# A change to a kernel

A Trainium2 kernel in Tile for eight cores. Each change is traced through the code before it is run; then its result is given, and at the end why.

## The inputs

From the reference program:

~~~python
D_MODEL = 1024
BATCH = 1
SEQ = 1024
DEPTH = 1
GRID_W = 64
CTX_LEN = 256
HEAD_DIM = 64
NA_HEADS = 8
NA_WIDTH = NA_HEADS * HEAD_DIM
NA_WIN_H = 8
NA_WIN_W = 16
HY_WIDTH = D_MODEL // 2
HY_ORDER = 2
HY_SHORT = 3
HY_EMB = 33
HY_BANDS = (HY_EMB - 1) // 2
HY_FFN = 64
HY_FAST_DECAY = 0.3
HY_SLOW_DECAY = 1.5
HY_TARGET = 1e-2
HY_FILTER_SCALE = 0.008
HY_PROJ = (HY_ORDER + 1) * HY_WIDTH
FFN_HIDDEN = -(-(8 * D_MODEL) // (3 * 256)) * 256
N_MOD = 6
ROPE_THETA = 10000.0
RMS_EPS = 1e-6
NEG_INF = -1e30
IN_SPLITS = (NA_WIDTH, 2 * NA_WIDTH, 3 * NA_WIDTH, 3 * NA_WIDTH + HY_WIDTH,
             3 * NA_WIDTH + 2 * HY_WIDTH, 3 * NA_WIDTH + HY_PROJ, 3 * NA_WIDTH + HY_PROJ + D_MODEL)
IN_WIDTH = 3 * NA_WIDTH + HY_PROJ + 2 * D_MODEL
kernel_name = 'hybrid_na_hyena_dit_block'
_drawn_inputs = setup_float32
def setup_float32(seed: int = 0) -> dict:
    key = jax.random.key(0)
    ks = jax.random.split(key, 32)
    f32 = jnp.float32
    def nrm(k, shape, scale):
        return jax.random.normal(k, shape, f32) * scale
    return {
        'x': nrm(ks[0], (BATCH, SEQ, D_MODEL), 1.0),
        'c': nrm(ks[1], (BATCH, D_MODEL), 1.0),
        'ctx': nrm(ks[2], (BATCH, CTX_LEN, D_MODEL), 1.0),
        'c_ctx': nrm(ks[3], (D_MODEL,), 1.0),
        'w_ada': nrm(ks[4], (DEPTH, D_MODEL, N_MOD * D_MODEL), D_MODEL ** -0.5),
        'b_ada': nrm(ks[5], (DEPTH, N_MOD * D_MODEL), 0.02),
        'norm1_g': 1.0 + nrm(ks[6], (DEPTH, D_MODEL), 0.02),
        'norm2_g': 1.0 + nrm(ks[7], (DEPTH, D_MODEL), 0.02),
        'w_in': nrm(ks[8], (DEPTH, D_MODEL, IN_WIDTH), D_MODEL ** -0.5),
        'na_rpb': nrm(ks[9], (DEPTH, NA_HEADS, 2 * NA_WIN_H - 1, 2 * NA_WIN_W - 1), 0.1),
        'hy_conv_w': nrm(ks[10], (DEPTH, HY_SHORT, HY_PROJ), HY_SHORT ** -0.5),
        'hy_conv_b': nrm(ks[11], (DEPTH, HY_PROJ), 0.02),
        'hy_ffn_w1': nrm(ks[12], (DEPTH, HY_EMB, HY_FFN), HY_EMB ** -0.5),
        'hy_ffn_b1': nrm(ks[13], (DEPTH, HY_FFN), 0.1),
        'hy_ffn_w2': nrm(ks[14], (DEPTH, HY_FFN, HY_FFN), HY_FFN ** -0.5),
        'hy_ffn_b2': nrm(ks[15], (DEPTH, HY_FFN), 0.1),
        'hy_sin_freq': 1.0 + nrm(ks[16], (DEPTH, HY_FFN), 0.05),
        'hy_ffn_w3': nrm(ks[17], (DEPTH, HY_FFN, 2 * HY_ORDER * HY_WIDTH), HY_FILTER_SCALE),
        'hy_bias': nrm(ks[18], (DEPTH, HY_ORDER, HY_WIDTH), 0.2),
        'w_na_o': nrm(ks[19], (DEPTH, NA_WIDTH, D_MODEL), NA_WIDTH ** -0.5),
        'w_hy_o': nrm(ks[20], (DEPTH, HY_WIDTH, D_MODEL), HY_WIDTH ** -0.5),
        'w_out': nrm(ks[21], (DEPTH, D_MODEL, D_MODEL), D_MODEL ** -0.5),
        'ffn_w1': nrm(ks[22], (DEPTH, D_MODEL, FFN_HIDDEN), D_MODEL ** -0.5),
        'ffn_w3': nrm(ks[23], (DEPTH, D_MODEL, FFN_HIDDEN), D_MODEL ** -0.5),
        'ffn_w2': nrm(ks[24], (DEPTH, FFN_HIDDEN, D_MODEL), FFN_HIDDEN ** -0.5),
        'final_g': 1.0 + nrm(ks[25], (D_MODEL,), 0.02),
    }
def setup_float32(seed=0):
    import zlib
    import numpy as np
    out = dict(_drawn_inputs(seed))
    spreads = {}
    factors = {'norm1_g': 3.081, 'norm2_g': 6.051, 'na_rpb': 8.0, 'final_g': 2.835}
    for name, (base, spread) in spreads.items():
        noise = np.random.default_rng([zlib.crc32(name.encode()), seed]).standard_normal(out[name].shape)
        drawn = base * np.exp(spread * noise) if base else spread * noise
        out[name] = __import__('jax').numpy.asarray(drawn.astype(out[name].dtype))
    for name, factor in factors.items():
        out[name] = (out[name] * factor).astype(out[name].dtype)
    return out
def setup_inputs():
    return {k: jnp.asarray(v).astype(jnp.bfloat16) for k, v in setup_float32(0).items()}
~~~

## The kernel

This version passes the check below. Parts that the changes do not touch are left out, as marked.

~~~python
import math
# ... lines 2 to 7 stand in the diff
ACT = mybir.ActivationFunctionType
ALU = mybir.AluOpType
AX = mybir.AxisListType
NEG = -1e30
GROUPS = [list(range(8))]
COLWIN = (0, 8, 24, 32)
def input_shard_spec():
# ... lines 15 to 20 stand in the diff
def _constants():
    out = {}
    ident = np.eye(128, dtype=np.float32)
    selqI = np.zeros((128, 64), np.float32)
    selqP = np.zeros((128, 64), np.float32)
    selkI = np.zeros((128, 64), np.float32)
# ... lines 27 to 39 left out
    rows, cols = t // 64, t % 64
# ... lines 41 to 63 left out
    L = 1024
    tl = np.linspace(0.0, 1.0, L)
# ... lines 66 to 85 left out
    ff = np.stack([blk(np.cos(we)), blk(np.sin(we)), blk(np.cos(wo)), blk(np.sin(wo))], 1)
# ... lines 87 to 90 left out
def kernel(tc, ins, outs):
    nc = tc.nc
    out = outs[0]
    C = {k: nc.inline_tensor(v, name="cst_" + k) for k, v in _constants().items()}
    pid = nc.sync.partition_id()
    from contextlib import ExitStack
    W = {k: ins[k] for k in ins}
    w_in = W["w_in"][0].rearrange("(k p) n -> p k n", p=128)
    w_ada = W["w_ada"][0].rearrange("(k p) n -> p k n", p=128)
    es = ExitStack()
    per = es.enter_context(tc.sbuf_pool(name="per", bufs=1))
    wt = es.enter_context(tc.sbuf_pool(name="wt", bufs=15))
    def wslot(shape, name, dt=BF):
        return wt.tile(shape, dt, name=name, tag="w")
# ... lines 105 to 172 stand in the diff
        nc.sync.dma_start(out=w3b[64 * g:64 * g + 64], in_=w3d[:, :, bass.ds(pid * 64, 64)])
# ... lines 174 to 191 stand in the diff
    nc.sync.dma_start(out=k_aug[64:80, :], in_=C["aug"][:, 1024:2048])
# ... lines 193 to 210 stand in the diff
            d0 = 4 if half == 0 else 0
            src = bass.AP(t1d.tensor, (16 * b + 15) * 736 + d0 * 32, [[32, 8], [-736, 16], [1, 384]])
# ... lines 213 to 246 stand in the diff
        u = P([128, 512], F32, "su", sA)
        nc.vector.tensor_scalar(u[:], ps[:, 0:512], frq[:, 0:1], frq[:, 1 + i:2 + i], ALU.mult, ALU.add)
        r = P([128, 512], F32, "sr", sA)
        nc.vector.tensor_scalar(r[:], u[:], MAGIC, MAGIC, ALU.add, ALU.subtract)
        nc.vector.tensor_tensor(out=u[:], in0=u[:], in1=r[:], op=ALU.subtract)
        h = P([128, 512], BF, name, sA)
        nc.scalar.activation(h[:], u[:], ACT.Sin, scale=SC)
        return h
    p1 = M()
    nc.tensor.matmul(p1[:], w1f[:], zt[:], start=True, stop=True)
# ... lines 257 to 261 left out
    for tl in range(8):
        par, b = tl // 4, tl % 4
        hf = b // 2
        lo = 256 * (b % 2)
        lhs = hid2[64 * hf:64 * hf + 64, lo:lo + 256].rearrange("h (p two) -> h p two", two=2)[:, :, par]
        ph = M([128, 256])
        nc.tensor.matmul(ph[:, 0:256], lhs, w3b[64 * hf:64 * hf + 64].rearrange("h a c -> h (a c)"), start=True, stop=True)
        nc.vector.tensor_tensor(
            out=hd[:, tl], in0=ph[:, 0:256].rearrange("p (a c) -> p a c", a=4),
            in1=decay[:, tl, :].unsqueeze(1).to_broadcast([128, 4, 64]), op=ALU.mult)
    nc.vector.memset(hd[0:1, 0, 2:4, :], 0.0)
    hybs = P([1, 128], F32, "hybs", sA)
    nc.vector.tensor_scalar(hybs[:], hyb[:], 1.0 / 1024, None, ALU.mult)
    nc.vector.tensor_tensor(out=hd[0:1, 0, 0:2, :], in0=hd[0:1, 0, 0:2, :], in1=hybs[:].rearrange("p (a c) -> p a c", a=2), op=ALU.add)
    hs = P([128, 8, 128], BF, "hs", sA)
    hm = P([128, 8, 128], BF, "hm", sA)
# ... lines 278 to 364 stand in the diff
        nc.sync.dma_start(out=t_[:], in_=w_in[:, :, 3072 + 512 * g:3584 + 512 * g])
        gw.append(t_)
    wo = []
    for g in range(2):
        t_ = wslot([128, 8, 512], "wo")
        nc.sync.dma_start(out=t_[0:64], in_=W["w_na_o"][0].rearrange("(h p) n -> p h n", p=64)[:, :, 512 * g:512 * g + 512])
        nc.sync.dma_start(out=t_[64:128], in_=W["w_hy_o"][0].rearrange("(h p) n -> p h n", p=64)[:, :, 512 * g:512 * g + 512])
        wo.append(t_)
    wout = []
    for g in range(2):
# ... lines 375 to 428 stand in the diff
            pr = M([64, 512])
            nc.tensor.matmul(pr[:], sI, qkc[:, tk], start=True, stop=False)
            nc.tensor.matmul(pr[:], sP, qks[:, tk], start=False, stop=True)
            if sI is selqI:
                nc.scalar.copy(dst[0:64, tk].rearrange("d (b r c) -> d r b c", b=4, r=8), pr[:].rearrange("d (r b c) -> d r b c", b=4, r=8)[:, ::-1])
# ... lines 434 to 444 stand in the diff
    vc = P([128, 2, 64], BF, "vc", sA)
    pkc = M([64, 256])
    for k in range(8):
        nc.tensor.matmul(pkc[:, 0:256], wq[:, k, 64:128], hcT[:, k, :], start=(k == 0), stop=(k == 7))
    nc.scalar.copy(kc[:], pkc[:, 0:256])
# ... lines 450 to 456 stand in the diff
        fw = P([128, 4, 4, 64], BF, "fw", sA)
        for jj in range(2):
            pf = M([128, 2, 4, 64])
            for j2 in range(2):
                j = 2 * jj + j2
                for kind in range(4):
                    par = kind // 2
                    for b in range(4):
                        nc.tensor.matmul(pf[:, j2, kind, :], ff[kind][:, b, 128 * j:128 * j + 128], zin(par * 4 + b), start=(b == 0), stop=(b == 3))
            nc.scalar.copy(fw[:, :, 2 * jj:2 * jj + 2, :], pf[:].rearrange("p j k c -> p k j c"))
        nc.vector.tensor_tensor(out=U[:, 0], in0=fw[:, 0:2], in1=fw[:, 2:4], op=ALU.add)
        nc.vector.tensor_tensor(out=U[:, 1], in0=fw[:, 0:2], in1=fw[:, 2:4], op=ALU.subtract)
        Uf = U[:].rearrange("p s k j c -> p s k (j c)")
        PC = P([128, 2, 2, 256], BF, "PC", sA)
        PS = P([128, 2, 2, 256], BF, "PS", sA)
        Kf = KK[:, o].rearrange("p k s j c -> p k s (j c)")
        nc.vector.tensor_tensor(out=PC[:], in0=Uf, in1=Kf[:, 0].unsqueeze(2).to_broadcast([128, 2, 2, 256]), op=ALU.mult)
        nc.vector.tensor_tensor(out=PS[:], in0=Uf, in1=Kf[:, 1].unsqueeze(2).to_broadcast([128, 2, 2, 256]), op=ALU.mult)
        Y = P([128, 2, 2, 256], BF, "Y", sA)
        nc.vector.tensor_tensor(out=Y[:, :, 0, :], in0=PC[:, :, 0, :], in1=PS[:, :, 1, :], op=ALU.subtract)
        nc.vector.tensor_tensor(out=Y[:, :, 1, :], in0=PS[:, :, 0, :], in1=PC[:, :, 1, :], op=ALU.add)
        Z = P([128, 2, 2, 4, 64], BF, "Z", sA)
        Zf = Z[:].rearrange("p s k j c -> p s k (j c)")
        nc.vector.tensor_tensor(out=Zf[:, 0], in0=Y[:, 0], in1=Y[:, 1], op=ALU.add)
        nc.vector.tensor_tensor(out=Zf[:, 1], in0=Y[:, 0], in1=Y[:, 1], op=ALU.subtract)
        py = M([128, 8, 64])
        for par in range(2):
            for b in range(4):
                n = 0
                for k in range(2):
                    mat = fi[:, k] if par == 0 else ff[2 + k]
                    for j in range(4):
# ... lines 489 to 497 stand in the diff
        def qv(t_, n):
            return t_[0:n, 128 * tile_:128 * tile_ + 128]
        S = psS.tile([128, 1024], F32, name="S", tag="S")
        kv = k_aug[:, :].rearrange("d (r c) -> d r c", c=64)[:, 4 * half:4 * half + 12, COLWIN[cb]:COLWIN[cb] + 32]
        nc.tensor.matmul(S[:, 0:384], qv(q_aug, 80), kv, start=True, stop=False)
        nc.tensor.matmul(S[:, 0:384], ident, Bt[:, tile_, :], start=False, stop=True)
        nc.tensor.matmul(S[:, 384:512], qv(qraw, 64), kc[:, 0:128], start=True, stop=True)
        nc.tensor.matmul(S[:, 512:640], qv(qraw, 64), kc[:, 128:256], start=True, stop=True)
        nm = sA.tile([128, 1], F32, name="nm", tag="nm", bufs=3)
        nc.vector.tensor_reduce(out=nm[:], in_=S[:, 0:640], axis=AX.X, op=ALU.max, negate=True)
        Pt = sA.tile([128, 640], BF, name="Pt", tag="Pt", bufs=2)
# ... lines 509 to 513 left out
        pT = M([128, 5, 128], BF)
# ... lines 515 to 522 left out
        for i in range(5):
            lhs = Vw[:, cb * 4 + half + i, :] if i < 3 else vc[:, i - 3, :]
            nc.tensor.matmul(po[:, 0:128], lhs, PT[:, i, :], start=(i == 0), stop=(i == 4))
        dst = yT[:, 0, :].rearrange("d (r c) -> d r c", c=64)[:, 8 * half:8 * half + 8, 16 * cb:16 * cb + 16]
        nc.scalar.copy(dst, po[:, 0:128].rearrange("d (r c) -> d r c", c=16)[:, ::-1])
    for tile_ in range(8):
        attn_tile(tile_)
    yR = P([128, 8, 128], BF, "yR")
    yv = yT[:].rearrange("d a (s t) -> d a s t", s=8)
    with tc.collective(replica_groups=GROUPS, shared_outs=[yR[:]], sems=1) as cc:
        inc = cc.remote_dma_broadcast_einops(yR[0:64], yv[:, 0], remote_sem=cc.sems[0], rearrange="R P S F -> S P R F")
# ... lines 534 to 540 stand in the diff
    yhv = yT[:, 1, :].rearrange("d (b p two) -> d two b p", two=2, p=128)
    for par in range(2):
        eng = nc.vector.tensor_copy if par else nc.scalar.copy
        eng(yhv[:, par], pyt[:, 4 * par:4 * par + 4, :])
    with tc.collective(replica_groups=GROUPS, shared_outs=[yR[:]], sems=1) as cc:
        inc = cc.remote_dma_broadcast_einops(yR[64:128], yv[:, 1], remote_sem=cc.sems[0], rearrange="R P S F -> S P R F")
        cc.wait_inc(cc.sems[0], inc, acquire=[yR[64:128]])
    xoT = P([128, 8, 128], BF, "xoT")
    px = M([128, 8, 128], BF)
    for k in range(8):
        nc.tensor.transpose(px[:, k, :], xo[:, 128 * k:128 * k + 128], ident)
# ... lines 552 to 563 left out
    sB = s2.enter_context(tc.sbuf_pool(name="sB", bufs=1, reuse_waits="tile"))
    psB = s2.enter_context(tc.psum_pool(name="psB", bufs=8))
    def B(shape=(128, 512), dt=F32, name="B"):
        return psB.tile(list(shape), dt, name=name, tag="B")
# ... lines 568 to 586 left out
    for g in range(2):
        pa = B([128, 4, 128])
        pb = B([128, 4, 128])
        for c in range(4):
            for i in range(8):
                nc.tensor.matmul(pa[:, c, :], wo[g][0:64, i, 128 * c:128 * c + 128], yR[0:64, i, :], start=(i == 0), stop=(i == 7))
            for i in range(8):
                nc.tensor.matmul(pb[:, c, :], wo[g][64:128, i, 128 * c:128 * c + 128], yR[64:128, i, :], start=(i == 0), stop=(i == 7))
        ma = sB.tile([128, 4, 128], BF, name="ma", tag="ma", bufs=2)
        mb = sB.tile([128, 4, 128], BF, name="mb", tag="mb", bufs=2)
        nc.vector.tensor_tensor(out=ma[:], in0=pa[:], in1=sg[:, 4 * g:4 * g + 4, :], op=ALU.mult)
        nc.vector.tensor_tensor(out=mb[:], in0=pb[:], in1=sg[:, 8 + 4 * g:12 + 4 * g, :], op=ALU.mult)
# ... lines 599 to 628 stand in the diff
        sl = slice(4 * hh, 4 * hh + 4)
        nc.vector.tensor_tensor(out=x1n[:, sl, :], in0=x1T[:, sl, :], in1=prb[:, 0:128].unsqueeze(1).to_broadcast([128, 4, 128]), op=ALU.mult)
        for c in range(4 * hh, 4 * hh + 4):
            if c % 2:
                nc.scalar.activation(h2T[:, c, :], x1n[:, c, :], ACT.Identity, bias=modd[:, 1, c:c + 1], scale=a2[:, c:c + 1])
            else:
                nc.vector.tensor_scalar(h2T[:, c, :], x1n[:, c, :], a2[:, c:c + 1], modd[:, 1, c:c + 1], ALU.mult, ALU.add)
    hidT = P([128, 22, 128], BF, "hidT", sB)
    for g in range(6):
        nb = 4 if g < 5 else 2
        pu = B([128, nb, 128])
# ... lines 640 to 651 left out
    for c in range(8):
        po = B([128, 128])
        for h in range(22):
            nc.tensor.matmul(po[:, 0:128], w2c[h // 4][:, h % 4, 128 * c:128 * c + 128], hidT[:, h, :], start=(h == 0), stop=(h == 21))
        nc.vector.scalar_tensor_tensor(x2T[:, c, :], po[:, 0:128], modd[:, 3, c:c + 1], x1T[:, c, :], ALU.mult, ALU.add)
        nc.scalar.activation(sq2[:, c, :], x2T[:, c, :], ACT.Square)
        nc.tensor.transpose(ptk[c // 4][:, c % 4, :], x2T[:, c, :], idf[:])
    for c in range(8):
        nc.tensor.matmul(pst2[:, 0:1], sq2[:, c, :], oneb[:], start=(c == 0), stop=(c == 7))
    rs3 = rstd_of(pst2, "n3")
# ... lines 662 to 671 stand in the diff
~~~

## The check

Each version is built for the chip and then run in the instruction-level simulator with its race detector on. The run must end, and the outputs must be finite and agree with the reference within bounds. A version can fail by a data race, a semaphore race, a deadlock, NaN or inf, wrong values, a read of memory that it has not written, or a refusal by the build. The simulator fills memory that was never written with NaN and refuses most reads of bytes that still belong to an earlier tile. Tile gives a tile its slot at its first write; tiles of one tag take their slots in the order in which the code first writes them, while other ready work may be reordered; a deadlock over slots is found when the kernel is built.

## Change 1, to the kernel above

~~~diff
--- before.py
+++ after.py
@@ -2,6 +2,7 @@
 import numpy as np
 import ml_dtypes
 import concourse.bass as bass
+from concourse.libnrt import PhysicalAddress, get_dma_mask_from_physical, logical_to_physical_core_id
 from concourse import mybir
 F32 = mybir.dt.float32
 BF = mybir.dt.bfloat16
@@ -15,6 +16,8 @@
     return {
         "na_rpb": (None, ("core_a", "core_b", "hbm"), None, None),
         "hy_bias": (None, None, ("core_a", "core_b", "hbm")),
+        "w_ada": (None, None, ("core_a", "core_b", "hbm")),
+        "b_ada": (None, ("core_a", "core_b", "hbm")),
     }
 def _bf(a):
     return np.ascontiguousarray(np.asarray(a, np.float32)).astype(ml_dtypes.bfloat16)
@@ -105,68 +108,58 @@
     dr = es.enter_context(tc.tile_pool(name="dr", bufs=1, space=bass.MemoryType.DRAM))
     def P(shape, dt, name, pool=per, **k):
         return pool.tile(shape, dt, name=name, **k)
+    s1 = ExitStack()
+    sL0 = ExitStack()
+    sA = sL0.enter_context(tc.sbuf_pool(name="sE", bufs=1))
+    rows = P([48, 128], BF, "rows")
+    nc.gpsimd.memset(rows[:], 0.0)
+    nc.scalar.dma_start(out=rows[0:8, :], in_=W["c"][0].rearrange("(k p) -> k p", p=128))
+    nc.scalar.dma_start(out=rows[8:16, :], in_=W["c_ctx"].rearrange("(k p) -> k p", p=128))
     sel = P([128, 384], BF, "sel")
     nc.sync.dma_start(out=sel[:], in_=C["sel"][:, :])
+    wads = []
+    for h in range(2):
+        wads.append(wslot([128, 4, 768], "wad"))
+        nc.sync.dma_start(out=wads[h][:], in_=w_ada[:, 4 * h:4 * h + 4, :])
+    nc.scalar.dma_start(out=rows[16:24, :], in_=W["norm1_g"][0].rearrange("(k p) -> k p", p=128))
+    nc.scalar.dma_start(out=rows[24:32, :], in_=W["norm2_g"][0].rearrange("(k p) -> k p", p=128))
     ident = sel[:, 0:128]
     selqI, selqP = sel[:, 128:192], sel[:, 192:256]
     selkI, selkP = sel[:, 256:320], sel[:, 320:384]
-    rows = P([48, 128], BF, "rows")
-    nc.gpsimd.memset(rows[:], 0.0)
-    nc.gpsimd.dma_start(out=rows[0:8, :], in_=W["c"][0].rearrange("(k p) -> k p", p=128))
-    nc.gpsimd.dma_start(out=rows[8:16, :], in_=W["c_ctx"].rearrange("(k p) -> k p", p=128))
-    nc.gpsimd.dma_start(out=rows[16:24, :], in_=W["norm1_g"][0].rearrange("(k p) -> k p", p=128))
-    nc.gpsimd.dma_start(out=rows[24:32, :], in_=W["norm2_g"][0].rearrange("(k p) -> k p", p=128))
-    pidg = nc.gpsimd.partition_id()
-    wad1 = P([128, 8, 256], BF, "wad1")
-    for m in range(2):
-        nc.sync.dma_start(out=wad1[:, :, 128 * m:128 * m + 128], in_=w_ada[:, :, bass.ds(pid * 128 + 1024 * m, 128)])
-    bad = P([2, 768], BF, "bad")
-    for m in range(6):
-        nc.gpsimd.dma_start(out=bad[0:1, 128 * m:128 * m + 128], in_=W["b_ada"][0:1, bass.ds(pidg * 128 + 1024 * m, 128)])
-    for m in range(2):
-        nc.gpsimd.dma_start(out=bad[1:2, 128 * m:128 * m + 128], in_=W["b_ada"][0:1, bass.ds(pidg * 128 + 1024 * m, 128)])
-    cw = W["hy_conv_w"][0]
-    for j in range(3):
-        for g in range(2):
-            nc.gpsimd.dma_start(out=rows[32 + j:33 + j, 64 * g:64 * g + 64], in_=cw[j:j + 1, bass.ds(pidg * 64 + 512 * g, 64)])
-        nc.gpsimd.dma_start(out=rows[35 + j:36 + j, 0:64], in_=cw[j:j + 1, bass.ds(pidg * 64 + 1024, 64)])
+    bad = P([12, 128], BF, "bad")
+    bsrc = W["b_ada"][0].rearrange("(b p) -> b p", p=128)
+    for v in range(2):
+        nc.scalar.dma_start(out=bad[6 * v:6 * v + 6, :], in_=bsrc)
     for i, nm in enumerate(("hy_sin_freq", "hy_ffn_b1", "hy_ffn_b2")):
-        for g in range(2):
-            nc.gpsimd.dma_start(out=rows[38 + i:39 + i, 64 * g:64 * g + 64], in_=W[nm][0:1, :])
+        nc.scalar.dma_start(out=rows[41 + i:42 + i, :].rearrange("a (g c) -> a g c", g=2), in_=W[nm][0:1, :].unsqueeze(1).to_broadcast([1, 2, 64]))
+    zt = P([97, 512], F32, "zt", sA)
+    nc.scalar.dma_start(out=zt[:], in_=C["z"][:, :])
+    w1b = P([97, 128], BF, "w1b", sA)
+    nc.gpsimd.memset(w1b[:], 0.0)
+    nc.scalar.dma_start(out=w1b[0:33, 0:64], in_=W["hy_ffn_w1"][0])
+    nc.scalar.dma_start(out=w1b[64:97, 64:128], in_=W["hy_ffn_w1"][0])
+    w2b = P([128, 128], BF, "w2b", sA)
+    nc.gpsimd.memset(w2b[:], 0.0)
+    nc.scalar.dma_start(out=w2b[0:64, 0:64], in_=W["hy_ffn_w2"][0])
+    nc.scalar.dma_start(out=w2b[64:128, 64:128], in_=W["hy_ffn_w2"][0])
+    cw = W["hy_conv_w"][0].rearrange("j (g n) -> j g n", g=3)
+    for g in range(2):
+        for j in range(3):
+            nc.sync.dma_start(out=rows[32 + 3 * j:35 + 3 * j, 64 * g:64 * g + 64], in_=cw[j][:, bass.ds(pid * 64, 64)])
     mh = P([128, 1], F32, "mh")
     nc.vector.memset(mh[:], -0.5)
-    s1 = ExitStack()
-    sL0 = ExitStack()
-    sA = sL0.enter_context(tc.sbuf_pool(name="sE", bufs=1))
     psS = s1.enter_context(tc.psum_pool(name="psS", bufs=2))
     psM = s1.enter_context(tc.psum_pool(name="psM", bufs=4))
     def M(shape=(128, 512), dt=F32, name="M", tag="M"):
         return psM.tile(list(shape), dt, name=name, tag=tag)
     xt = []
     ctxt = []
-    xd = W["x"][0].rearrange("(t p) d -> t p d", p=128)
-    cd = W["ctx"][0].rearrange("(t p) d -> t p d", p=128)
-    for T in range(8):
-        x_ = sA.tile([128, 1024], BF, name="xtok", tag="xtok", bufs=4)
-        nc.sync.dma_start(out=x_[:], in_=xd[T])
-        xt.append(x_)
-    for T in range(2):
-        x_ = sA.tile([128, 1024], BF, name="xtok", tag="xtok", bufs=4)
-        nc.sync.dma_start(out=x_[:], in_=cd[T])
-        ctxt.append(x_)
-    wqk = wslot([128, 8, 6, 64], "wqk")
-    for s, base in enumerate((0, 512, 1536, 2048, 2560, 1024)):
-        nc.sync.dma_start(out=wqk[:, :, s, :], in_=w_in[:, :, bass.ds(pid * 64 + base, 64)])
-    zt = P([97, 512], F32, "zt", sA)
-    nc.sync.dma_start(out=zt[:], in_=C["z"][:, :])
-    w1b = P([97, 128], BF, "w1b", sA)
-    nc.gpsimd.memset(w1b[:], 0.0)
-    nc.gpsimd.dma_start(out=w1b[0:33, 0:64], in_=W["hy_ffn_w1"][0])
-    nc.gpsimd.dma_start(out=w1b[64:97, 64:128], in_=W["hy_ffn_w1"][0])
-    w2b = P([128, 128], BF, "w2b", sA)
-    nc.gpsimd.memset(w2b[:], 0.0)
-    nc.gpsimd.dma_start(out=w2b[0:64, 0:64], in_=W["hy_ffn_w2"][0])
-    nc.gpsimd.dma_start(out=w2b[64:128, 64:128], in_=W["hy_ffn_w2"][0])
+    xd = W["x"][0].rearrange("(t p) d -> p t d", p=128)
+    for h in range(4):
+        if h % 2 == 0:
+            xh = wslot([128, 4, 1024], "xh")
+        nc.sync.dma_start(out=xh[:, 2 * (h % 2):2 * (h % 2) + 2], in_=xd[:, 2 * h:2 * h + 2])
+        xt += [xh[:, 2 * (h % 2) + i] for i in range(2)]
     w3b = P([128, 4, 64], BF, "w3b", sA)
     w3d = W["hy_ffn_w3"][0].rearrange("h (a c) -> h a c", a=4)
     for g in range(2):
@@ -174,18 +167,27 @@
     decay = P([128, 8, 64], F32, "decay", sA)
     nc.sync.dma_start(out=decay[:], in_=C["decay"][:, :, bass.ds(pid * 64, 64)])
     hyb = P([1, 128], BF, "hyb", sA)
-    nc.gpsimd.dma_start(out=hyb[:], in_=W["hy_bias"].rearrange("a b c -> a (b c)"))
-    cbb = P([128, 192], BF, "cbb")
-    for g in range(3):
-        nc.gpsimd.dma_start(out=cbb[:, 64 * g:64 * g + 64], in_=W["hy_conv_b"][0:1, bass.ds(pidg * 64 + 512 * g, 64)].partition_broadcast(128))
-    rope = wslot([128, 2048], "rope", F32)
-    nc.sync.dma_start(out=rope[:], in_=C["rope"][:, :])
+    nc.scalar.dma_start(out=hyb[:], in_=W["hy_bias"].rearrange("a b c -> a (b c)"))
+    wqk = wslot([128, 8, 6, 64], "wqk")
+    wv = w_in[:, :, 0:3072].rearrange("p k (s n) -> p k s n", s=6)
+    for s in range(6):
+        nc.sync.dma_start(out=wqk[:, :, s, :], in_=wv[:, :, s, bass.ds(pid * 64, 64)])
     ffs = []
     for g in range(2):
         t_ = wslot([128, 2, 4, 512], "ff")
         nc.sync.dma_start(out=t_[:], in_=C["ff"][:, 4096 * g:4096 * g + 4096].rearrange("p (a b n) -> p a b n", a=2, b=4))
         ffs.append(t_)
     ff = [ffs[0][:, 0], ffs[0][:, 1], ffs[1][:, 0], ffs[1][:, 1]]
+    rope = wslot([128, 2048], "rope", F32)
+    nc.sync.dma_start(out=rope[:], in_=C["rope"][:, :])
+    call = wslot([128, 2, 1024], "call")
+    nc.sync.dma_start(out=call[:], in_=W["ctx"][0].rearrange("(t p) d -> p t d", p=128))
+    ctxt = [call[:, T] for T in range(2)]
+    xo = P([128, 1024], BF, "xo")
+    nc.sync.dma_start(out=xo[:], in_=W["x"][0][bass.ds(pid * 128, 128), :])
+    cbb = P([128, 192], BF, "cbb")
+    cbv = W["hy_conv_b"][0:1, :].rearrange("a (g n) -> a g n", g=3)
+    nc.sync.dma_start(out=cbb[:].rearrange("p (g c) -> p g c", g=3), in_=cbv[0][:, bass.ds(pid * 64, 64)].partition_broadcast(128))
     q_aug = P([80, 1024], BF, "q_aug")
     k_aug = P([80, 1024], BF, "k_aug")
     nc.sync.dma_start(out=q_aug[64:80, :], in_=C["aug"][:, 0:1024])
@@ -193,18 +195,18 @@
     rpad = dr.tile([1, 800], BF, name="rpad")
     zrow = P([1, 800], BF, "zrow", sA)
     nc.gpsimd.memset(zrow[:], 0.0)
-    nc.gpsimd.dma_start(out=zrow[:, 160:625], in_=W["na_rpb"].rearrange("a h d e -> (a h) (d e)"))
-    nc.gpsimd.dma_start(out=rpad[:], in_=zrow[:])
+    nc.scalar.dma_start(out=zrow[:, 160:625], in_=W["na_rpb"].rearrange("a h d e -> (a h) (d e)"))
+    nc.scalar.dma_start(out=rpad[:], in_=zrow[:])
     cmask = P([64, 736], BF, "cmask", sA)
     nc.sync.dma_start(out=cmask[:], in_=C["colmask"][:, :])
     T1 = P([64, 736], BF, "T1", sA)
     for b in range(4):
         off = 160 - 4 * 31 + COLWIN[b] - 16 * b
         src = bass.AP(rpad.tensor, off, [[1, 16], [31, 23], [1, 32]])
-        nc.gpsimd.dma_start(out=T1[16 * b:16 * b + 16, :].rearrange("c (d j) -> c d j", j=32), in_=src)
+        nc.scalar.dma_start(out=T1[16 * b:16 * b + 16, :].rearrange("c (d j) -> c d j", j=32), in_=src)
     nc.gpsimd.tensor_tensor(out=T1[:], in0=T1[:], in1=cmask[:], op=ALU.add)
     t1d = dr.tile([64, 736], BF, name="t1d")
-    nc.gpsimd.dma_start(out=t1d[:], in_=T1[:])
+    nc.sync.dma_start(out=t1d[:], in_=T1[:])
     Bt = P([128, 8, 384], BF, "Bt")
     for half in range(2):
         for b in range(4):
@@ -213,34 +215,41 @@
             nc.sync.dma_start(out=Bt[:, half * 4 + b, :], in_=src)
     fi = wslot([128, 2, 4, 512], "fi")
     nc.sync.dma_start(out=fi[:], in_=C["fi"][:, :].rearrange("p (a b n) -> p a b n", a=2, b=4))
-    wad2 = wslot([128, 8, 512], "wad2")
-    for m in range(4):
-        nc.sync.dma_start(out=wad2[:, :, 128 * m:128 * m + 128], in_=w_ada[:, :, bass.ds(pid * 128 + 1024 * (m + 2), 128)])
+    idf = P([128, 128], F32, "idf")
+    nc.vector.tensor_copy(idf[:], ident)
     pt = M([128, 48], BF)
     nc.tensor.transpose(pt[:, 0:48], rows[:], ident[0:48, 0:48])
     vec = P([128, 48], F32, "vec")
     nc.vector.tensor_copy(vec[:], pt[:, 0:48])
-    sil = P([128, 16], BF, "sil")
+    sil = P([128, 16], F32, "sil")
     nc.scalar.activation(sil[:], vec[:, 0:16], ACT.Silu)
-    silv = sil[:].rearrange("p (v k) -> p k v", v=2)
-    pm = M([2, 256])
-    for k in range(8):
-        nc.tensor.matmul(pm[0:2, 0:256], silv[:, k, :], wad1[:, k, :], start=(k == 0), stop=(k == 7))
-    mr1 = P([2, 256], F32, "mr1")
-    nc.vector.tensor_tensor(out=mr1[:], in0=pm[0:2, 0:256], in1=bad[:, 0:256], op=ALU.add)
-    mg1 = wslot([2, 8, 256], "mg1", F32)
-    with tc.collective(replica_groups=GROUPS, shared_outs=[mg1[:]], sems=1) as cc:
-        inc = cc.remote_dma_broadcast_einops(mg1[:], mr1[:], remote_sem=cc.sems[0], repeat="R p f -> S p R f")
-        cc.wait_inc(cc.sems[0], inc, acquire=[mg1[:]])
-    idf = P([128, 128], F32, "idf")
-    nc.vector.tensor_copy(idf[:], ident)
+    silq = P([128, 8, 2, 2], BF, "silq")
+    sv = sil[:].rearrange("p (v k) -> p k v", v=2)
+    nc.vector.tensor_copy(silq[:, :, 0, :], sv)
+    nc.vector.tensor_tensor(out=silq[:, :, 1, :], in0=sv, in1=silq[:, :, 0, :], op=ALU.subtract)
+    pm = M([128, 6, 4])
+    for b in range(6):
+        for k in range(8):
+            nc.tensor.matmul(pm[:, b, :], wads[k // 4][:, k % 4, 128 * b:128 * b + 128], silq[:, k].rearrange("p h v -> p (h v)"), start=(k == 0), stop=(k == 7))
+    mlo = P([128, 6, 2], F32, "mlo")
+    nc.vector.tensor_copy(mlo[:], pm[:, :, 2:4])
+    mcol = P([128, 2, 6], F32, "mcol")
+    nc.vector.tensor_tensor(out=mcol[:].rearrange("p v b -> p b v"), in0=pm[:, :, 0:2], in1=mlo[:], op=ALU.add)
+    pmr = M([12, 128])
+    nc.tensor.transpose(pmr[:, 0:128], mcol[:].rearrange("p v b -> p (v b)"), idf[:])
+    mr = P([12, 128], F32, "mr")
+    nc.vector.tensor_tensor(out=mr[:], in0=pmr[:, 0:128], in1=bad[:], op=ALU.add)
+    mg = P([12, 8, 128], F32, "mg")
+    with tc.collective(replica_groups=GROUPS, shared_outs=[mg[:]], sems=1) as cc:
+        inc = cc.remote_dma_broadcast_einops(mg[:], mr[:], remote_sem=cc.sems[0], repeat="R p f -> S p R f")
+        cc.wait_inc(cc.sems[0], inc, acquire=[mg[:]])
     w1f = P([97, 128], F32, "w1f", sA)
     nc.vector.tensor_copy(w1f[:], w1b[:])
     frq = P([128, 3], F32, "frq", sA)
     I2P = 1.0 / (2 * math.pi)
-    nc.vector.tensor_scalar(frq[:, 0:1], vec[:, 38:39], I2P, None, ALU.mult)
+    nc.vector.tensor_scalar(frq[:, 0:1], vec[:, 41:42], I2P, None, ALU.mult)
     for i in range(2):
-        nc.vector.tensor_tensor(out=frq[:, 1 + i:2 + i], in0=frq[:, 0:1], in1=vec[:, 39 + i:40 + i], op=ALU.mult)
+        nc.vector.tensor_tensor(out=frq[:, 1 + i:2 + i], in0=frq[:, 0:1], in1=vec[:, 42 + i:43 + i], op=ALU.mult)
     MAGIC = 12582912.0
     SC = 6.283185
     def sin_layer(ps, i, name):
@@ -278,87 +287,69 @@
     hdv = hd[:].rearrange("p t (d a) c -> p t d (a c)", d=2)
     nc.vector.tensor_tensor(out=hs[:], in0=hdv[:, :, 0, :], in1=hdv[:, :, 1, :], op=ALU.add)
     nc.vector.tensor_tensor(out=hm[:], in0=hdv[:, :, 0, :], in1=hdv[:, :, 1, :], op=ALU.subtract)
-    KK = P([128, 2, 2, 2, 4, 64], BF, "KK")
-    for j in range(4):
-        pk = M([128, 4, 128])
-        for kind, src in enumerate((hs, hm, hs, hm)):
-            par = kind // 2
-            for b in range(4):
-                nc.tensor.matmul(pk[:, kind, :], ff[kind][:, b, 128 * j:128 * j + 128], src[:, par * 4 + b, :], start=(b == 0), stop=(b == 3))
-        od = sA.tile([128, 2, 128], F32, name="kod", tag="kod", bufs=2)
-        nc.scalar.copy(od[:], pk[:, 2:4, :])
-        for o in range(2):
-            ev = pk[:, 0:2, 64 * o:64 * o + 64]
-            ov = od[:, :, 64 * o:64 * o + 64]
-            nc.vector.tensor_tensor(out=KK[:, o, :, 0, j, :], in0=ev, in1=ov, op=ALU.add)
-            nc.vector.tensor_tensor(out=KK[:, o, :, 1, j, :], in0=ev, in1=ov, op=ALU.subtract)
     def norm_tile(x_, i):
         ss = sA.tile([128, 1], F32, name="ss", tag="ss", bufs=4)
         xn = sA.tile([128, 1024], BF, name="xn", tag="xn", bufs=6)
-        junk = xn
         if i % 2 == 0:
-            nc.scalar.activation(junk[:], x_[:], ACT.Square, accum_out=ss[:])
+            nc.scalar.activation(xn[:], x_, ACT.Square, accum_out=ss[:])
         else:
-            nc.vector.scalar_tensor_tensor(junk[:], x_[:], 1.0, x_[:], ALU.mult, ALU.mult, accum_out=ss[:])
+            nc.vector.scalar_tensor_tensor(xn[:], x_, 1.0, x_, ALU.mult, ALU.mult, accum_out=ss[:])
         ms = sA.tile([128, 1], F32, name="ms", tag="ms", bufs=4)
-        nc.gpsimd.tensor_scalar(ms[:], ss[:], 1.0 / 1024, 1e-6, ALU.mult, ALU.add)
+        nc.vector.tensor_scalar(ms[:], ss[:], 1.0 / 1024, 1e-6, ALU.mult, ALU.add)
         rs = sA.tile([128, 1], F32, name="rs", tag="rs", bufs=4)
         nc.gpsimd.tensor_tensor(out=rs[:], in0=ms[:], in1=mh[:], op=ALU.pow)
-        nc.vector.tensor_scalar(xn[:], x_[:], rs[:], None, ALU.mult)
+        nc.vector.tensor_scalar(xn[:], x_, rs[:], None, ALU.mult)
         return xn
-    xns = [norm_tile(xt[T], T) for T in range(8)]
-    pmc = M([128, 2, 8, 2])
-    for m in range(2):
-        for r in range(8):
-            nc.tensor.transpose(pmc[:, m, r, :], mg1[:, r, 128 * m:128 * m + 128], idf[0:2, 0:2])
-    modc = P([128, 2, 8, 2], F32, "modc")
-    nc.vector.tensor_copy(modc[:], pmc[:])
+    hTs = [wslot([128, 8, 512], "hT") for _ in range(2)]
+    for h in range(2):
+        xns = [norm_tile(xt[4 * h + T], T) for T in range(4)]
+        for k in range(8):
+            pT = M([128, 4, 128], BF)
+            for i in range(4):
+                nc.tensor.transpose(pT[:, i, :], xns[i][:, 128 * k:128 * k + 128], ident)
+            if k % 2 == 0:
+                nc.scalar.copy(hTs[h][:, k, :], pT[:].rearrange("p a b -> p (a b)"))
+            else:
+                nc.vector.tensor_copy(hTs[h][:, k, :], pT[:].rearrange("p a b -> p (a b)"))
+    pmc = M([128, 8, 12])
+    for r in range(8):
+        nc.tensor.transpose(pmc[:, r, :], mg[:, r, :], idf[0:12, 0:12])
+    modc = P([128, 2, 48], F32, "modc")
+    nc.vector.tensor_copy(modc[:].rearrange("p v (i b) -> p i v b", b=6), pmc[:].rearrange("p i (v b) -> p i v b", v=2))
     g1v = vec[:, 16:24]
     aS = P([128, 2, 8], F32, "aS")
     for v in range(2):
-        nc.vector.scalar_tensor_tensor(aS[:, v, :], modc[:, 1, :, v], 1.0, g1v, ALU.add, ALU.mult)
-    def transpose_scale(xn_list, dst, v, tok0):
+        nc.vector.scalar_tensor_tensor(aS[:, v, :], modc[:, v, 8:16], 1.0, g1v, ALU.add, ALU.mult)
+    a2 = P([128, 8], F32, "a2")
+    nc.vector.scalar_tensor_tensor(a2[:], modc[:, 0, 32:40], 1.0, vec[:, 24:32], ALU.add, ALU.mult)
+    modd = modc[:, 0, 16:48].rearrange("p (m k) -> p m k", m=4)
+    shb = P([128, 8, 2], BF, "shb")
+    nc.vector.tensor_copy(shb[:, :, 0], modc[:, 0, 0:8])
+    nc.vector.tensor_tensor(out=shb[:, :, 1], in0=modc[:, 0, 0:8], in1=shb[:, :, 0], op=ALU.subtract)
+    wq0 = wqk[:].rearrange("p k s c -> p k (s c)")
+    wqs = wslot([128, 8, 384], "wqs")
+    for k in range(8):
+        nc.vector.tensor_scalar(wqs[:, k, :], wq0[:, k, :], aS[:, 0, k:k + 1], None, ALU.mult)
+    pbi = M([128, 3, 2])
+    for g in range(3):
+        for k in range(8):
+            nc.tensor.matmul(pbi[:, g, :], wq0[:, k, 128 * g:128 * g + 128], shb[:, k, :], start=(k == 0), stop=(k == 7))
+    pbc = P([128, 4], F32, "pbc")
+    blo = P([128, 3], F32, "blo")
+    nc.vector.tensor_copy(blo[:], pbi[:, :, 1])
+    nc.vector.tensor_tensor(out=pbc[:, 0:3], in0=pbi[:, :, 0], in1=blo[:], op=ALU.add)
+    nc.vector.tensor_scalar(pbc[:, 3:4], pbc[:, 0:1], 0.125, None, ALU.mult)
+    def mod_transpose(xn_list, dst, v):
         n = len(xn_list)
         for k in range(8):
             pT = M([128, n, 128], BF)
             for i in range(n):
                 nc.tensor.transpose(pT[:, i, :], xn_list[i][:, 128 * k:128 * k + 128], ident)
-            o = dst[:, k, tok0:tok0 + 128 * n]
             i_ = pT[:].rearrange("p a b -> p (a b)")
             if k % 2 == 0:
-                nc.scalar.activation(o, i_, ACT.Identity, bias=modc[:, 0, k, v:v + 1], scale=aS[:, v, k:k + 1])
+                nc.scalar.activation(dst[:, k, :], i_, ACT.Identity, bias=modc[:, v, k:k + 1], scale=aS[:, v, k:k + 1])
             else:
-                nc.vector.tensor_scalar(o, i_, aS[:, v, k:k + 1], modc[:, 0, k, v:v + 1], ALU.mult, ALU.add)
-    hTs = [wslot([128, 8, 512], "hT") for _ in range(2)]
-    hcT = P([128, 8, 256], BF, "hcT")
-    transpose_scale(xns[0:4], hTs[0], 0, 0)
-    transpose_scale(xns[4:8], hTs[1], 0, 0)
-    cns = [norm_tile(ctxt[T], T) for T in range(2)]
-    transpose_scale(cns, hcT, 1, 0)
-    hTo = P([128, 8, 128], BF, "hTo")
-    hdr = dr.tile([128, 8, 1024], BF, name="hdr")
-    for n in range(2):
-        nc.sync.dma_start(out=hdr[:, :, 512 * n:512 * n + 512], in_=hTs[n][:])
-    nc.sync.dma_start(out=hTo[:], in_=hdr[:, :, bass.ds(pid * 128, 128)])
-    pm2 = M([2, 512])
-    for k in range(8):
-        nc.tensor.matmul(pm2[0:2, :], silv[:, k, :], wad2[:, k, :], start=(k == 0), stop=(k == 7))
-    mr2 = P([1, 512], BF, "mr2")
-    nc.vector.tensor_tensor(out=mr2[:], in0=pm2[0:1, :], in1=bad[0:1, 256:768], op=ALU.add)
-    mg2 = wslot([1, 8, 512], "mg2")
-    with tc.collective(replica_groups=GROUPS, shared_outs=[mg2[:]], sems=1) as cc:
-        inc = cc.remote_dma_broadcast_einops(mg2[:], mr2[:], remote_sem=cc.sems[0], repeat="R p f -> S p R f")
-        cc.wait_inc(cc.sems[0], inc, acquire=[mg2[:]])
-    pmd = M([128, 4, 8])
-    for m in range(4):
-        for r in range(8):
-            nc.tensor.matmul(pmd[:, m, r:r + 1], mg2[:, r, 128 * m:128 * m + 128], ident[0:1, 0:1], start=True, stop=True)
-    modd = P([128, 4, 8], F32, "modd")
-    nc.vector.tensor_copy(modd[:], pmd[:])
-    a2 = P([128, 8], F32, "a2")
-    nc.vector.scalar_tensor_tensor(a2[:], modd[:, 2, :], 1.0, vec[:, 24:32], ALU.add, ALU.mult)
-    xo = P([128, 1024], BF, "xo")
-    nc.sync.dma_start(out=xo[:], in_=W["x"][0][bass.ds(pid * 128, 128), :])
+                nc.vector.tensor_scalar(dst[:, k, :], i_, aS[:, v, k:k + 1], modc[:, v, k:k + 1], ALU.mult, ALU.add)
     gw = []
     for g in range(4):
         t_ = wslot([128, 8, 512], "gw")
@@ -375,54 +366,73 @@
         t_ = wslot([128, 8, 512], "wout")
         nc.sync.dma_start(out=t_[:], in_=W["w_out"][0].rearrange("(k p) n -> p k n", p=128)[:, :, 512 * g:512 * g + 512])
         wout.append(t_)
-    sL0.close()
-    sA = s1.enter_context(tc.sbuf_pool(name="sL", bufs=1, reuse_waits="tile"))
-    wq = wqk[:].rearrange("p k s c -> p k (s c)")
-    upB = P([128, 1032], BF, "upB", sA)
-    upC = P([128, 1032], BF, "upC", sA)
+    qraw = P([64, 1024], BF, "qraw")
+    qkc = P([128, 1024], BF, "qkc")
+    qks = P([128, 1024], BF, "qks")
+    upB = P([128, 1032], BF, "upB")
+    upC = P([128, 1032], BF, "upC")
     for u_ in (upB, upC):
         nc.gpsimd.memset(u_[:, 0:1], 0.0)
         nc.gpsimd.memset(u_[:, 1025:1032], 0.0)
-    qraw = P([64, 1024], BF, "qraw", sA)
-    qkc = P([128, 1024], BF, "qkc", sA)
-    qks = P([128, 1024], BF, "qks", sA)
     for n in range(2):
         tk = slice(512 * n, 512 * n + 512)
         for grp in (1, 2, 0):
             pp = M()
             for k in range(8):
-                nc.tensor.matmul(pp[:], wq[:, k, 128 * grp:128 * grp + 128], hTs[n][:, k, :], start=(k == 0), stop=(k == 7))
+                nc.tensor.matmul(pp[:], wqs[:, k, 128 * grp:128 * grp + 128], hTs[n][:, k, :], start=(k == 0), stop=(k == 7))
             if grp == 1:
-                nc.scalar.copy(upB[:, 1 + 512 * n:513 + 512 * n], pp[:])
+                nc.scalar.activation(upB[:, 1 + 512 * n:513 + 512 * n], pp[:], ACT.Identity, bias=pbc[:, 1:2])
             elif grp == 2:
-                nc.vector.tensor_copy(upC[:, 1 + 512 * n:513 + 512 * n], pp[:])
+                nc.vector.tensor_scalar(upC[:, 1 + 512 * n:513 + 512 * n], pp[:], pbc[:, 2:3], None, ALU.add)
             else:
-                nc.scalar.activation(qraw[:, tk].rearrange("d (b r c) -> d r b c", b=4, r=8), pp[0:64, :].rearrange("d (r b c) -> d r b c", b=4, r=8)[:, ::-1], ACT.Copy, scale=0.125)
-                nc.vector.tensor_tensor(out=qkc[:, tk], in0=pp[:], in1=rope[:, 512 * n:512 * n + 512], op=ALU.mult)
-                nc.vector.tensor_tensor(out=qks[:, tk], in0=pp[:], in1=rope[:, 1024 + 512 * n:1536 + 512 * n], op=ALU.mult)
-    dB = P([128, 3, 128], BF, "dB", sA)
-    dC = P([64, 3, 64], BF, "dC", sA)
+                nc.scalar.activation(qraw[:, tk].rearrange("d (b r c) -> d r b c", b=4, r=8), pp[0:64, :].rearrange("d (r b c) -> d r b c", b=4, r=8)[:, ::-1], ACT.Identity, bias=pbc[0:64, 3:4], scale=0.125)
+                nc.vector.scalar_tensor_tensor(qkc[:, tk], pp[:], pbc[:, 0:1], rope[:, 512 * n:512 * n + 512], ALU.add, ALU.mult)
+                nc.vector.scalar_tensor_tensor(qks[:, tk], pp[:], pbc[:, 0:1], rope[:, 1024 + 512 * n:1536 + 512 * n], ALU.add, ALU.mult)
+    cns = [norm_tile(ctxt[T], T) for T in range(2)]
+    hcT = P([128, 8, 256], BF, "hcT")
+    mod_transpose(cns, hcT, 1)
+    hTo = P([128, 8, 128], BF, "hTo")
+    mod_transpose([norm_tile(xo[:], 1)], hTo, 0)
+    KK = P([128, 2, 2, 2, 4, 64], BF, "KK")
+    for j in range(4):
+        pk = M([128, 4, 128])
+        for kind, src in enumerate((hs, hm, hs, hm)):
+            par = kind // 2
+            for b in range(4):
+                nc.tensor.matmul(pk[:, kind, :], ff[kind][:, b, 128 * j:128 * j + 128], src[:, par * 4 + b, :], start=(b == 0), stop=(b == 3))
+        od = sA.tile([128, 2, 128], F32, name="kod", tag="kod", bufs=2)
+        nc.scalar.copy(od[:], pk[:, 2:4, :])
+        for o in range(2):
+            ev = pk[:, 0:2, 64 * o:64 * o + 64]
+            ov = od[:, :, 64 * o:64 * o + 64]
+            nc.vector.tensor_tensor(out=KK[:, o, :, 0, j, :], in0=ev, in1=ov, op=ALU.add)
+            nc.vector.tensor_tensor(out=KK[:, o, :, 1, j, :], in0=ev, in1=ov, op=ALU.subtract)
+    sL0.close()
+    sA = s1.enter_context(tc.sbuf_pool(name="sL", bufs=1, reuse_waits="tile"))
+    wq = wq0
+    dH = P([128, 3, 64], BF, "dH", sA)
+    dX = P([128, 3, 128], BF, "dX", sA)
     for j in range(3):
-        nc.vector.tensor_scalar(dB[:, j, :], ident, vec[:, 32 + j:33 + j], None, ALU.mult)
-        nc.vector.tensor_scalar(dC[:, j, :], ident[0:64, 0:64], vec[0:64, 35 + j:36 + j], None, ALU.mult)
-    zB = P([128, 8, 128], BF, "zB", sA)
-    zC = P([128, 8, 64], BF, "zC", sA)
+        nc.vector.tensor_scalar(dH[64:128, j, :], ident[64:128, 64:128], vec[64:128, 32 + 3 * j:33 + 3 * j], None, ALU.mult)
+        for g in range(2):
+            hs_ = slice(64 * g, 64 * g + 64)
+            nc.vector.tensor_scalar(dX[hs_, j, :], ident[hs_, :], vec[hs_, 33 + g + 3 * j:34 + g + 3 * j], None, ALU.mult)
+    zH = P([128, 8, 64], BF, "zH", sA)
+    zX = P([128, 8, 128], BF, "zX", sA)
+    def taps(u_, b, par, j):
+        s_ = 256 * b + par + j
+        return u_[:, s_:s_ + 256].rearrange("c (p two) -> c p two", two=2)[:, :, 0]
+    pC = M([128, 8, 64])
+    for tl in range(8):
+        for j in range(3):
+            nc.tensor.matmul(pC[:, tl, :], taps(upB[64:128], tl % 4, tl // 4, j), dH[64:128, j, :], start=(j == 0), stop=(j == 2))
+    nc.vector.tensor_tensor(out=zH[:], in0=pC[:], in1=cbb[:, 0:64].unsqueeze(1).to_broadcast([128, 8, 64]), op=ALU.add)
     for par in range(2):
         pB = M([128, 4, 128])
         for b in range(4):
             for j in range(3):
-                s = 256 * b + par + j
-                lhs = upB[:, s:s + 256].rearrange("c (p two) -> c p two", two=2)[:, :, 0]
-                nc.tensor.matmul(pB[:, b, :], lhs, dB[:, j, :], start=(j == 0), stop=(j == 2))
-        nc.vector.tensor_tensor(out=zB[:, 4 * par:4 * par + 4, :], in0=pB[:], in1=cbb[:, 0:128].unsqueeze(1).to_broadcast([128, 4, 128]), op=ALU.add)
-    pC = M([128, 8, 64])
-    for tl in range(8):
-        par, b = tl // 4, tl % 4
-        for j in range(3):
-            s = 256 * b + par + j
-            lhs = upC[0:64, s:s + 256].rearrange("c (p two) -> c p two", two=2)[:, :, 0]
-            nc.tensor.matmul(pC[:, tl, :], lhs, dC[:, j, :], start=(j == 0), stop=(j == 2))
-    nc.vector.tensor_tensor(out=zC[:], in0=pC[:], in1=cbb[:, 128:192].unsqueeze(1).to_broadcast([128, 8, 64]), op=ALU.add)
+                nc.tensor.matmul(pB[:, b, :], taps(upC, b, par, j), dX[:, j, :], start=(j == 0), stop=(j == 2))
+        nc.vector.tensor_tensor(out=zX[:, 4 * par:4 * par + 4, :], in0=pB[:], in1=cbb[:, 64:192].unsqueeze(1).to_broadcast([128, 4, 128]), op=ALU.add)
     for n in range(2):
         tk = slice(512 * n, 512 * n + 512)
         for dst, sI, sP in ((q_aug, selqI, selqP), (k_aug, selkI, selkP)):
@@ -434,11 +444,11 @@
             else:
                 nc.scalar.copy(dst[0:64, tk], pr[:])
     pv = M([128, 16, 64], BF)
-    vst = P([128, 4, 512], BF, "vst", sA)
+    vst = P([64, 4, 512], BF, "vst", sA)
     for cb in range(4):
-        nc.gpsimd.tensor_copy(vst[64:128, cb, :].rearrange("d (r c) -> d r c", c=32), upC[64:128, 1:1025].rearrange("d (r c) -> d r c", c=64)[:, :, COLWIN[cb]:COLWIN[cb] + 32])
+        nc.gpsimd.tensor_copy(vst[0:64, cb, :].rearrange("d (r c) -> d r c", c=32), upB[0:64, 1:1025].rearrange("d (r c) -> d r c", c=64)[:, :, COLWIN[cb]:COLWIN[cb] + 32])
         for rc in range(4):
-            nc.tensor.transpose(pv[:, cb * 4 + rc, :], vst[64:128, cb, 128 * rc:128 * rc + 128], ident[64:128, 64:128])
+            nc.tensor.transpose(pv[:, cb * 4 + rc, :], vst[0:64, cb, 128 * rc:128 * rc + 128], ident[0:64, 0:64])
     Vw = P([128, 16, 64], BF, "Vw", sA)
     nc.vector.tensor_copy(Vw[:], pv[:])
     kc = P([64, 256], BF, "kc", sA)
@@ -450,7 +460,7 @@
     pvc = M([128, 2, 64])
     for T in range(2):
         for k in range(8):
-            nc.tensor.matmul(pvc[:, T, :], hcT[:, k, 128 * T:128 * T + 128], wq[:, k, 320:384], start=(k == 0), stop=(k == 7))
+            nc.tensor.matmul(pvc[:, T, :], hcT[:, k, 128 * T:128 * T + 128], wq[:, k, 128:192], start=(k == 0), stop=(k == 7))
     nc.vector.tensor_copy(vc[:], pvc[:])
     def long_conv(zin, o, name):
         U = P([128, 2, 2, 4, 64], BF, "U", sA)
@@ -489,9 +499,9 @@
                         nc.tensor.matmul(py[:, par * 4 + b, :], mat[:, j, 128 * b:128 * b + 128], Z[:, par, k, j, :], start=(n == 0), stop=(n == 7))
                         n += 1
         return py
-    py = long_conv(lambda tl: zB[:, tl, 0:64], 0, "0")
+    py = long_conv(lambda tl: zH[:, tl, :], 0, "0")
     z1 = P([128, 8, 64], BF, "z1", sA)
-    nc.vector.tensor_tensor(out=z1[:], in0=py[:], in1=zB[:, :, 64:128], op=ALU.mult)
+    nc.vector.tensor_tensor(out=z1[:], in0=py[:], in1=zX[:, :, 0:64], op=ALU.mult)
     yT = P([64, 2, 1024], BF, "yT", sA)
     def attn_tile(tile_):
         half, cb = tile_ // 4, tile_ % 4
@@ -534,7 +544,7 @@
         cc.wait_inc(cc.sems[0], inc, acquire=[yR[0:64]])
     py = long_conv(lambda tl: z1[:, tl, :], 1, "1")
     yh = P([128, 8, 64], BF, "yh", sA)
-    nc.vector.tensor_tensor(out=yh[:], in0=py[:], in1=zC[:], op=ALU.mult)
+    nc.vector.tensor_tensor(out=yh[:], in0=py[:], in1=zX[:, :, 64:128], op=ALU.mult)
     pyt = M([64, 8, 128], BF)
     for tl in range(8):
         nc.tensor.transpose(pyt[:, tl, :], yh[:, tl, :], ident)
@@ -599,30 +609,31 @@
         nc.vector.tensor_tensor(out=mT[:, 4 * g:4 * g + 4, :], in0=ma[:], in1=mb[:], op=ALU.add)
     x1T = P([128, 8, 128], F32, "x1T", sB)
     sq = P([128, 8, 128], BF, "sq", sB)
-    ones = P([128, 128], F32, "ones", sB)
-    nc.vector.memset(ones[:], 1.0)
     oneb = P([128, 1], BF, "oneb", sB)
     nc.vector.memset(oneb[:], 1.0)
-    pst = B([128, 1])
+    onesb = P([128, 128], BF, "onesb", sB)
+    nc.vector.memset(onesb[:], 1.0)
+    mhb = P([128, 128], F32, "mhb", sB)
+    nc.vector.memset(mhb[:], -0.5)
     for c in range(8):
         po = B([128, 128])
         for k in range(8):
             nc.tensor.matmul(po[:, 0:128], wout[c // 4][:, k, 128 * (c % 4):128 * (c % 4) + 128], mT[:, k, :], start=(k == 0), stop=(k == 7))
         nc.vector.scalar_tensor_tensor(x1T[:, c, :], po[:, 0:128], modd[:, 0, c:c + 1], xoT[:, c, :], ALU.mult, ALU.add)
         nc.scalar.activation(sq[:, c, :], x1T[:, c, :], ACT.Square)
+    pst = B([128, 128])
     for c in range(8):
-        nc.tensor.matmul(pst[:, 0:1], sq[:, c, :], oneb[:], start=(c == 0), stop=(c == 7))
+        nc.tensor.matmul(pst[:, 0:128], onesb[:], sq[:, c, :], start=(c == 0), stop=(c == 7))
     def rstd_of(ps, name):
         ms = P([128, 1], F32, name + "m", sB)
         nc.vector.tensor_scalar(ms[:], ps[:, 0:1], 1.0 / 1024, 1e-6, ALU.mult, ALU.add)
         rs = P([128, 1], F32, name + "r", sB)
         nc.gpsimd.tensor_tensor(out=rs[:], in0=ms[:], in1=mh[:], op=ALU.pow)
         return rs
-    rs2 = rstd_of(pst, "n2")
-    dg = P([128, 128], F32, "dg", sB)
-    nc.vector.tensor_scalar(dg[:], idf[:], rs2[:], None, ALU.mult)
-    prb = B([128, 128])
-    nc.tensor.matmul(prb[:, 0:128], ones[:], dg[:], start=True, stop=True)
+    msb = P([128, 128], F32, "msb", sB)
+    nc.vector.tensor_scalar(msb[:], pst[:, 0:128], 1.0 / 1024, 1e-6, ALU.mult, ALU.add)
+    prb = P([128, 128], F32, "prb", sB)
+    nc.gpsimd.tensor_tensor(out=prb[:], in0=msb[:], in1=mhb[:], op=ALU.pow)
     x1n = P([128, 8, 128], F32, "x1n", sB)
     h2T = P([128, 8, 128], BF, "h2T", sB)
     for hh in range(2):
@@ -662,10 +673,25 @@
     y = P([128, 1024], BF, "y", sB)
     for hh in range(2):
         nc.vector.scalar_tensor_tensor(y[:, 512 * hh:512 * hh + 512], ptk[hh][:].rearrange("p a b -> p (a b)"), rs3[:], fg[:, 512 * hh:512 * hh + 512], ALU.mult, ALU.mult)
-    every = P([128, 8, 1024], BF, "every", sB)
-    with tc.collective(replica_groups=GROUPS, shared_outs=[every[:]], sems=1) as cc:
-        inc = cc.remote_dma_broadcast_einops(every[:], y[:], remote_sem=cc.sems[0], repeat="R p f -> S p R f")
-        cc.wait_inc(cc.sems[0], inc, acquire=[every[:]])
-    nc.sync.dma_start(out=out[0].rearrange("(r p) d -> p r d", p=128), in_=every[:])
+    ev = [wslot([128, 4, 1024], "ev") for _ in range(2)]
+    with tc.collective(replica_groups=GROUPS, shared_outs=[ev[0][:], ev[1][:]], sems=1) as cc:
+        for arm in tc.SwitchCoreId([mybir.EngineType.Pool], n=256):
+            me = arm.logical % 8
+            dst = PhysicalAddress.from_phys(logical_to_physical_core_id(arm.logical - me, arm.node_id_4), node_id=arm.node_id_4)
+            assert dst.rid == arm.pa.rid
+            if me:
+                cc.remote_dma(ev[me // 4][:, me % 4, :], y[:], remote_sem=cc.sems[0], pid=dst.pnc, routing_id=dst.rid,
+                              dma_engine_mask=get_dma_mask_from_physical(arm.pa.phys, dst.phys))
+            else:
+                cc.wait_entry_barrier(synchronizes=[])
+                tot = 0
+                for r in range(1, 8):
+                    src = logical_to_physical_core_id(arm.logical + r, arm.node_id_4)
+                    tot += get_dma_mask_from_physical(src, arm.pa.phys).bit_count()
+                cc.wait_inc(cc.sems[0], tot, acquire=[ev[0][:], ev[1][:]])
+    od_ = out[0].rearrange("(r p) d -> p r d", p=128)
+    nc.scalar.dma_start(out=od_[:, 0, :], in_=y[:])
+    nc.sync.dma_start(out=od_[:, 1:4], in_=ev[0][:, 1:4])
+    nc.sync.dma_start(out=od_[:, 4:8], in_=ev[1][:])
     s2.close()
     es.close()
~~~

### Trace

1. The hunks, in order:
   - Import of routing helpers.
   - `input_shard_spec` splits `w_ada` on columns and `b_ada` on its last axis.
   - Prologue: `sE` opens earlier, `wads` (2 × tag "w"), `bad` [12,128], conv taps in `rows[32:41]`, sine rows at 41 to 43, x through `xh` (2 × "w"), small DMAs on ACT.
   - `wqk` in natural order, `call`, `xo`, `cbb` in one DMA.
   - `rpad`/`T1` DMAs on ACT, `t1d` on SP.
   - Modulation: `silq`, `pm`, `mcol`, `pmr`, `mg`, one gather instead of two.
   - Norm: `hTs` unmodulated, `modc` [128,2,48], `wqs`, `pbi`, `pbc`. `hdr` is gone.
   - Projection with bias; `KK` moved; `qraw`, `qkc`, `qks`, `upB`, `upC` moved to `per`.
   - Conv: `dH`, `dX`, `zH`, `zX`; `vst` and `pvc` re-indexed.
   - Second norm through `onesb` and `prb` in SBUF.
   - Tail: `every` replaced by `ev` and a `SwitchCoreId` collective.

2. Sharding. 6144/8 = 768 columns per core, hence `wads` [128,4,768] twice and `bsrc` [6,128]. `cw[j]` is [3,512], cut to [3,64], and goes to `rows[32+3j:35+3j]`: j=0 fills 32–34, j=2 fills 38–40. The sine rows are 41, 42 and 43, below 48, and the readers use `vec[:, 41:42]` and `vec[:, 42+i:43+i]`. These agree.

3. Does the modulation product have the right layout? `silq[:, k]` flattens (h v): columns 0,1 are the high parts, 2,3 the low. `pm[:, b, :]` accumulates k=0..7, and groups b run one after another in one bank. A later `start` clears bits only, never finished data, as the Trainium skill says of PSUM. `mlo` copies columns 2:4 before the add, so that add has one PSUM input. `mcol` (v b) transposes to 12 rows v·6+b, and `bad` holds six rows twice at 6v. The bias matches.

4. The gather. `mg` [12,8,128] puts rank r at `mg[:, r, :]`. Transpose r writes `pmc[:, r, :]`, and `modc` index is 6i+b: r=0 gives 0–5, r=3 gives 18–23, r=7 gives 42–47. Global block m·8+k follows: shift 0:8, scale 8:16, gate 16:24, then `modd` 0..3 = gate1, shift2, scale2, gate2. The unchanged readers use `modd[:, 0]`, `[:, 1]` and `[:, 3]` for these, and `a2` reads 32:40. Closed.

5. Projection algebra. `hTs` holds xn; `wqs` = W·aS; `pbi` = W·shift in high and low parts. The bias is added only to `upB`/`upC` columns 1..1024, while 0 and 1025:1032 stay zero, which is the conv padding. `qraw`: scale 0.125 on the input and bias `pbc[:,3]` = 0.125·bias, matching ScalarE's func(scale·in+bias) in the Trainium skill. `qkc` and `qks` use (pp + bias)·rope. Context and own tokens take full modulation through `mod_transpose` and meet unscaled weights, `wq` for the context and `gw` for the own tokens. No double scaling.

6. Column groups. s = 0..5 is q, k, v, hy0, hy1, hy2. grp 1 puts v on partitions 0:64 and hy0 on 64:128 of `upB`; grp 2 puts hy1, hy2 in `upC`. `vst` reads `upB[0:64]`, `pvc` reads columns 128:192 (v), `kc` reads 64:128 (k). `dH[64:128]` uses column 32+3j (hy0); `dX` uses 33+g+3j, so g=0 gives hy1 and g=1 gives hy2. `dX` writes all 128 columns in both halves, so no byte is unwritten. `cbb` 0:64 goes to `zH` and 64:192 to `zX`; z1 multiplies hy1 and yh multiplies hy2. Before, `zB` held 1536 and 2048, `zC` 2560: the same streams.

7. Slots of tag "w", 15. First writes: wad 2, xh 2 (4), wqk 5, ff 7, rope 8, call 9, fi 10, hT 12, wqs 13, gw 14–17, wo 18–19, wout 20–21. gw2, gw3 and the two wo need four released slots, such as the two wad slots, freed by `pm`, and the two xh slots, freed by the norms. At wout the live ones are wqk, ff×2, rope, call, fi, hT×2, wqs, gw×4, wo×2 = 15. Could wout block its own release? call needs only the context norms; hT, wqs and rope need the projections, whose DMAs precede wout in code. No cycle here. The FFN slots before `ev` are in left-out lines.

8. `xn` has six buffers: four written, transposed, four more, then two and one. Each wait is on transposes already in code before it.

9. Space. `per` loses wad1 4096, bad 1536, mr1 and mr2 2048, modc, modd and sil 288 = 7968. It gains mg 4096, qraw/qkc/qks 6144, upB/upC 4128, mr 512, modc 384, bad 256 and about 290 in small tiles = 15810. The net is +7.8 KB, while `sE` loses 8192 of `xtok`. The early peak does not grow. `sL` loses 10 KB and `sB` 16 KB of `every`.

10. DRAM order. `t1d` is written on SP and read on SP through `bass.AP(t1d.tensor, ...)`; queue order alone would not suffice, since the Trainium skill says DMAs on one queue are not ordered in completion. The earlier GpSimd write and SP read went through the same tile, so the dependency is tile-tracked. `rpad` is likewise a tile.

11. Second norm. `onesb` as lhsT sums `sq` over partitions into every row of `pst` [128,128]; `msb` reads PSUM on VectorE, and the GpSimd `pow` reads only SBUF `msb`, `mhb`. `prb` varies by token along the free dimension, as the `x1n` reader wants. Legal and equal.

12. Tail. On rank me = 1..7 `y` goes to `ev[me // 4][:, me % 4, :]`: 1 → ev[0] slot 1, 4 → ev[1] slot 0, 7 → ev[1] slot 3. Rank 0 waits for a total formed from the same mask function with the same pair of addresses, with one semaphore and one final wait, so no partial value is used. `wait_entry_barrier` stands only in the leader arm; senders would need the barrier inside `remote_dma`, which is not printed. Rank 0 stores `y`, ev[0] 1:4 and ev[1] 0:4; ev[0] slot 0 is neither written nor read. Closed for rank 0.

13. What do ranks 1 to 7 do? They receive nothing, yet run `out=od_[:, 1:4], in_=ev[0][:, 1:4]`. Their `ev` bytes have no writer under that name other than the `shared_outs` declaration. If other ranks' outputs are compared, or the simulator checks these bytes for ownership, this fails as F or G. Which rank's `out` is read is not printed. The code names rank 0 as the sole destination, consistent with output read there. The suspicion stays partly open.

14. Weighing: arithmetic, slots and space close for rank 0. The riskiest access is the `ev` read; on rank 0 `cc.wait_inc(cc.sems[0], tot, acquire=[ev[0][:], ev[1][:]])` closes it, while the other ranks rest on unprinted conventions. The forecast is a pass, with a stale `ev` read as the main doubt.

Verdict before the run: it passes the check (chance of passing: 66 in 100).

### Result

The version read memory that it had not written, or went out of bounds.

~~~text
concourse.bass_interp.WorkerFailure: Worker process crashed during simulation: 5 (exit code 1)
Worker 5 raised RuntimeError: Attempt to read data for sbuf tensor ev_2590 (id: 242) accessed memory that's potentially conflicting with
- wf_1683 (line 107, id: 200)
~~~

## Trying a fix

Step 13 found this fault. Worker 5 is one of its receiving-nothing ranks; `ev_2590` is an `ev` tile it stores, and `wf_1683`, made at line 107 by `wslot`, is the earlier owner of those bytes. A local write on every core, before the collective, has to claim them.

~~~diff
--- before.py
+++ after.py
@@ -675,4 +675,6 @@
         nc.vector.scalar_tensor_tensor(y[:, 512 * hh:512 * hh + 512], ptk[hh][:].rearrange("p a b -> p (a b)"), rs3[:], fg[:, 512 * hh:512 * hh + 512], ALU.mult, ALU.mult)
     ev = [wslot([128, 4, 1024], "ev") for _ in range(2)]
+    for e_ in ev:
+        nc.vector.memset(e_[:], 0.0)
     with tc.collective(replica_groups=GROUPS, shared_outs=[ev[0][:], ev[1][:]], sems=1) as cc:
         for arm in tc.SwitchCoreId([mybir.EngineType.Pool], n=256):
~~~

Both `ev` tiles get a local first write on all eight cores, so the stores of ranks 1 to 7 read owned, finite bytes. `shared_outs` should order the memset on rank 0 before the arriving rows. Slots and space are unchanged. The risks are that ordering, and a comparison of the other ranks' `out`, which would hold zeros outside their own stored block. Chance of passing: 77 in 100.

The patched version passed the check.

The run confirms that a local write claims the bytes (not run on a chip). It only quiets the check: ranks 1 to 7 store zeros instead of stale bytes. The cause's "A local write on every core" that "has to claim them" is too strong: keeping the `ev` stores off those ranks would also remove the read (untested).

## Why change 1 failed

The deciding rule is the check's: most reads of bytes that still belong to an earlier tile are refused, as this store's was, and a declaration or a count supplies none. Before the change, the broadcast into `every` wrote all eight cores' copies. The pass with zeros shows that these rows on ranks 1 to 7 are not compared, so on a chip the reported read most likely spoils nothing that is used (not run).

The trace in hindsight. Step 13 reached the place, then left it "partly open", on the ground that which rank's `out` is read is not printed. That question decides only whether values are compared. The ownership check acts at the read itself, and the stores stand outside the arms, so all eight cores execute them. Step 13 also left open whether the `shared_outs` declaration counts as a write; the refused read shows that it does not.

Step 14 then ranked a fault certain on seven cores as a doubt, resting it on "unprinted conventions". The `cc.wait_inc(...)` that it relies on announces bytes that arrive on rank 0 only. In step 12, "Closed for rank 0" is right about the data but says nothing of the other ranks.

To carry over. When a gather sent to every core becomes a send to one core, check each read after the join on the cores that receive nothing: a buffer that is read there needs a local write there first, or the read must be kept off those cores, because a count that is waited for supplies no bytes.
